# A change to a kernel

A Trainium2 kernel in raw Bass. Each change is traced through the code before it is run; then its result is given, and at the end why.

## The inputs

From the reference program:

~~~python
D_MODEL = 2048
BATCH = 1
SEQ = 256
DEPTH = 2
CHUNK = 64
N_META = 16
ROPE_THETA = 500000.0
NORM_EPS = 1e-5
N_A_LAYERS = DEPTH // 2
N_B_LAYERS = DEPTH - N_A_LAYERS
A_HEADS = 8
A_HEAD_DIM = D_MODEL // (2 * A_HEADS)
A_ROT = A_HEAD_DIM // 4
A_QBLOCK = 128
B_HEAD_DIM = 64
B_Q_HEADS = D_MODEL // B_HEAD_DIM
B_KV_HEADS = 4
B_GROUP = B_Q_HEADS // B_KV_HEADS
B_ROT = B_HEAD_DIM // 4
WINDOW = 128
WINDOW_CHUNKS = WINDOW // CHUNK
DEPTH_2 = 1
Q_BLOCK = 128
SB_HEAD_DIM = 128
SB_WIDTH = D_MODEL // 4
SB_HEADS = SB_WIDTH // SB_HEAD_DIM
FOX_HEAD_DIM = 128
FOX_WIDTH = D_MODEL // 4
FOX_HEADS = FOX_WIDTH // FOX_HEAD_DIM
RWKV_HEAD_DIM = 64
RWKV_WIDTH = D_MODEL // 2
RWKV_HEADS = RWKV_WIDTH // RWKV_HEAD_DIM
DECAY_LORA = 64
AAA_LORA = 64
GATE_LORA = 160
RWKV_IN = 3 * RWKV_WIDTH + DECAY_LORA + AAA_LORA + GATE_LORA
N_BRANCHES = 3
N_IN = 3 * SB_WIDTH + 3 * FOX_WIDTH + FOX_HEADS + RWKV_IN + N_BRANCHES * D_MODEL
D_FF = 4 * D_MODEL
RMS_EPS = 1e-6
def setup_inputs(seed=0):
    out = dict(first_inputs(seed))
    for name, value in second_inputs(seed + 1).items():
        if name != "x":
            out[name + "_2"] = value
    return out
def setup_inputs(seed=0):
    import zlib
    import numpy as np
    out = dict(_drawn_inputs(seed))
    spreads = {}
    factors = {'a_lambda_k2': 3.162,
     'a_subln': 4.431,
     'kv_norm': 8.0,
     'b_norm': 8.0,
     'b_sinks': 8.0,
     'rwkv_k_k_2': 51.884,
     'rwkv_ln_w_2': 2.737,
     'rwkv_ln_b_2': 25.241}
    for name, (base, spread) in spreads.items():
        noise = np.random.default_rng([zlib.crc32(name.encode()), seed]).standard_normal(out[name].shape)
        drawn = base * np.exp(spread * noise) if base else spread * noise
        out[name] = jnp.asarray(drawn.astype(out[name].dtype))
    for name, factor in factors.items():
        out[name] = (out[name] * factor).astype(out[name].dtype)
    return out
~~~

## The kernel

This version passes the check below. Parts that the changes do not touch are left out, as marked.

~~~python
from contextlib import ExitStack
import concourse.bass as bass
import numpy as np
from concourse import mybir
ALU = mybir.AluOpType
ACT = mybir.ActivationFunctionType
F32 = mybir.dt.float32
F32R = mybir.dt.float32r
AX = mybir.AxisListType
D = 2048
SEQ = 256
META = 16
NT = SEQ + META
# ... lines 14 to 36 left out
    at, n = {}, 0
    for name, size in sizes:
        at[name] = (n, n + size)
# ... lines 40 to 46 left out
C_AT, C_N = columns([("ident", 128), ("ones", 128), ("hones", 128), ("tri", 128), ("after", 128),
                     ("not_after", 128), ("future", 128), ("id64", 64), ("strict", 64), ("incl", 64), ("lev1t", 64)]
                    + [(f"lev{b}", 64) for b in LEVELS]
                    + [("reset", 512), ("cos_a", META + NT), ("sin_a", META + NT), ("cos_b", NT), ("sin_b", NT),
                       ("low", 128), ("high", 128), ("neg", 64), ("sel", 4 * 128)])
class Steps:
    def __init__(self, sem, names):
        self.sem, self.per = sem, len(names)
        self.at_ = {n: k + 1 for k, n in enumerate(names)}
        assert len(self.at_) == self.per
        self.now = 0
    def step(self, name):
        self.now += 1
        if self.at_[name] != self.now:
            raise ValueError(f"step {name} out of order, at {self.now}")
        self.now %= self.per
        return 1
    def at(self, name, i=0):
        return self.at_[name] + self.per * i
# ... lines 66 to 77 left out
def build(nc, w, x, params, consts, lora, rows, out, spill):
    with ExitStack() as ctx:
        def sb(name, shape, dtype=F32):
            return ctx.enter_context(nc.sbuf_tensor(name, shape, dtype))
# ... lines 82 to 86 left out
        P = sb("P", [128, P_N])
        xT = sb("xT", [128, KT, NT])
        hh, hl = sb("hh", [128, KT, NT], F32R), sb("hl", [128, KT, NT], F32R)
        og = sb("og", [128, KT, NT])
        st = sb("st", [128, 64])
        eps = sb("eps", [128, 6])
        ARENA = nc.sbuf_bytes_remaining // 4 - 8
# ... lines 94 to 99 stand in the diff
            pass
        PAIR = 2 * KT * SEQ
        ps = ctx.enter_context(nc.psum_tensor("ps", [128, 8, 512], F32))
        def c(name, rows=128):
            a, b = C_AT[name]
            return C[0:rows, a:b]
        def p(name, k=0, rows=128):
            return P[0:rows, P_AT[name][0] + k:P_AT[name][0] + k + 1]
        def carve(sizes):
            got, at = {}, 0
            for name, *shape in sizes:
                n = int(np.prod(shape))
                v = arena[:, at:at + n]
                if len(shape) == 2:
                    v = v.rearrange("p (a b) -> p a b", a=shape[0])
                got[name] = v
                at += n
            if at > ARENA:
                raise ValueError(f"arena: {at} of {ARENA}")
            return got
# ... lines 120 to 125 left out
        def phase(name, **steps):
            return {e: Steps(sem(f"{name}_{e}"), s.split()) for e, s in steps.items()}
# ... lines 128 to 140 left out
        def tile(pe, phase_name, t, i, per, parts, n, m=128, ready=None, late=()):
# ... lines 142 to 144 left out
            for acc, rh, rl, kts in parts:
                for kt in kts:
# ... lines 147 to 153 left out
                    nc.tensor.matmul(acc[0:m, 0:n], wh[:, slot, kt, 0:m], rl[:, kt, 0:n],
                                     start=False, stop=False)
            for acc, rh, rl, kts in parts:
# ... lines 157 to 162 left out
        def token_tile(pe, q, ahead, k, accs, rh, rl, late=()):
            slot = q % 2
            high, low = (x[:, slot, :, :].rearrange("p (k c) n -> p k (c n)", k=4) for x in (wh, wl))
# ... lines 166 to 168 left out
            for j in range(4):
                for b, acc in enumerate(accs):
                    tokens = slice(128 * b, 128 * b + 128)
                    nc.tensor.matmul(acc, rh[:, 4 * k + j, tokens], high[:, j, :], start=(k == 0 and j == 0),
                                     stop=False)
                    nc.tensor.matmul(acc, rl[:, 4 * k + j, tokens], high[:, j, :], start=False, stop=False)
            for j in range(4):
                if j % 2 == 0:
                    pe.wait_ge(lo_done, 2 * q + j // 2 + 1 + 2 * ahead)
                for b, acc in enumerate(accs):
                    tokens = slice(128 * b, 128 * b + 128)
                    ins = nc.tensor.matmul(acc, rh[:, 4 * k + j, tokens], low[:, j, :], start=False,
# ... lines 181 to 183 left out
        def opening(pe, phase_name, acc, rh, rl, n, split, t=0):
            q = FIRST[phase_name] + t
            pe.wait_ge(hi_done, q + 1)
            for kts in (range(12), range(12, KT)):
                for kt in kts:
# ... lines 189 to 191 left out
                    nc.tensor.matmul(acc[:, 0:n], wh[:, q % 2, kt, :], rl[:, kt, 0:n], start=False, stop=False)
# ... lines 193 to 198 left out
        def opening_two(pe, phase_name, accs, rh, rl, n, split):
            for kts in (range(12), range(12, KT)):
                for t, acc in enumerate(accs):
                    q = FIRST[phase_name] + t
                    pe.wait_ge(hi_done, q + 1)
                    for kt in kts:
# ... lines 205 to 207 left out
                        nc.tensor.matmul(acc[:, 0:n], wh[:, q % 2, kt, :], rl[:, kt, 0:n], start=False, stop=False)
# ... lines 209 to 215 left out
        def opening_by_quarter(pe, phase_name, accs, rh, rl, n, split):
            first_ = FIRST[phase_name]
            def high(t, kts):
                for kt in kts:
                    nc.tensor.matmul(accs[t][:, 0:n], wh[:, (first_ + t) % 2, kt, :], rh[:, kt, 0:n], start=(kt == 0),
                                     stop=False)
                    nc.tensor.matmul(accs[t][:, 0:n], wh[:, (first_ + t) % 2, kt, :], rl[:, kt, 0:n], start=False,
                                     stop=False)
            def low(t, kts):
# ... lines 225 to 232 left out
            for k in range(2):
                pe.wait_ge(split.V.sem, split.V.at(f"l{k}"))
                high(0, range(4 * k, 4 * k + 4))
            low(0, range(8))
            pe.wait_ge(hi_done, first_ + 2)
            high(1, range(8))
            pe.wait_ge(split.V.sem, split.V.at("l2"))
            high(0, range(8, 12))
            low(0, range(8, 12))
            high(1, range(8, 12))
            low(1, range(12))
            pe.wait_ge(split.V.sem, split.V.at("l3"))
            high(0, range(12, KT))
            low(0, range(12, KT)).then_inc(tile_done, 1)
            high(1, range(12, KT))
            low(1, range(12, KT)).then_inc(tile_done, 1)
        def part(pe, phase_name, t, k, acc, rh, rl, n):
# ... lines 250 to 253 left out
            if k < 4:
                for kt in range(4 * k, 4 * k + 4):
                    nc.tensor.matmul(acc[:, 0:n], wh[:, slot, kt, :], rh[:, kt, 0:n], start=(kt == 0), stop=False)
                    ins = nc.tensor.matmul(acc[:, 0:n], wh[:, slot, kt, :], rl[:, kt, 0:n], start=False, stop=False)
# ... lines 258 to 265 left out
        def mm(o, lhsT, rhs, start=True, stop=True):
            return nc.tensor.matmul(o, lhsT, rhs, start=start, stop=stop)
# ... lines 268 to 330 left out
        class Factor:
# ... lines 332 to 344 left out
            def dve_col(self, eng):
# ... lines 346 to 355 left out
                eng.wait_ge(self.A.sem, self.A.at("root"))
                nc.vector.reciprocal(self.col, self.col)\
                    .then_inc(V.sem, V.step("col"))
            def act(self, eng):
                eng.wait_ge(self.V.sem, self.V.at("meta"))
                nc.scalar.activation(self.col, self.col, ACT.Sqrt)\
                    .then_inc(self.A.sem, self.A.step("root"))
# ... lines 363 to 368 left out
        class TwoNorms:
# ... lines 370 to 415 left out
            def dve_col(self, eng):
                V = self.V
                eng.wait_ge(self.T.sem, self.T.at("sum"))
                nc.vector.tensor_scalar(self.col[:, 0:2], self.means[:, 0:2], 1e-5, None, ALU.add)\
                    .then_inc(V.sem, V.step("v1"))
                eng.wait_ge(V.sem, V.at("v1"))
# ... lines 422 to 424 left out
                eng.wait_ge(self.A.sem, self.A.at("root"))
                nc.vector.reciprocal(self.col, self.col)\
                    .then_inc(V.sem, V.step("col"))
            def act_root(self, eng):
                eng.wait_ge(self.V.sem, self.V.at("v2"))
                nc.scalar.activation(self.col, self.col, ACT.Sqrt)\
                    .then_inc(self.A.sem, self.A.step("root"))
            def pe_all(self, eng):
                eng.wait_ge(self.V.sem, self.V.at("col"))
                for k in range(4):
                    ins = mm(self.running[:, 128 * k:128 * k + 128], self.col[:, k:k + 1].to_broadcast([128, 128]),
                             c("ident"))
# ... lines 437 to 443 left out
            def dve_pair(self, eng):
# ... lines 445 to 456 left out
                def rest(k):
                    f = slice(4 * k, 4 * k + 4)
                    eng.wait_ge(A.sem, A.at(f"n{k}"))
                    nc.vector.tensor_tensor(hl[:, f, 0:n], self.normed(k), hh[:, f, 0:n].bitcast(F32), ALU.subtract)\
# ... lines 461 to 480 left out
        class Quarters:
            size = 4
            class V:
                pass
# ... lines 485 to 488 left out
        class Product:
            def __init__(self, name, units, rhs, n, dst, add, split, after=None):
                self.split, self.after = split, after
                self.units, self.rhs, self.n, self.dst, self.add = units, rhs, n, dst, add
                self.V = phase(name, v=" ".join(f"t{t}" for t in range(8)))["v"]
            def high(self, eng, t, quarters):
# ... lines 495 to 503 left out
            def low(self, eng, t, quarters):
# ... lines 505 to 514 left out
            def ends_two(self, eng):
                eng.wait_ge(SB["v"].sem, SB["v"].at("gate", STEPS_B - 1))
                self.low(eng, 0, range(3))
                self.high(eng, 1, range(3))
                self.low(eng, 1, range(3))
                for t in range(2):
                    self.high(eng, t, range(3, 4))
                    self.low(eng, t, range(3, 4)).then_inc(tile_done, 1)
# ... lines 523 to 576 left out
                    if t:
                        early.dve(eng, t - 1)
                early.dve(eng, 15)
        SI = phase("start", a="h0 h1 h2 h3 h4 h5 q0 q1 q2 q3",
                   v=f"l0 l1 hi l2 l3 a0 a1 a2 f1 s{KT - 1} rs ck cm sk sm qs ns")
        squares_a = arena[:, ARENA - 16 * NT:ARENA].rearrange("p (k a n) -> p k a n", k=4, a=4)
        class Tokens:
# ... lines 584 to 597 stand in the diff
        ROOT = 40
        BLOCK1, META_Q = 144, 416
        lam_steps = phase("lam", v="prod1 prod2 diff neg", t="sum", a="exp")
        def lam_pe(pe):
            pe.wait_ge(lam_steps["v"].sem, lam_steps["v"].at("prod2"))
            mm(ps[:, 6, 0:2], c("ones"), st[:, LAM + 1:LAM + 3])\
                .then_inc(lam_steps["t"].sem, lam_steps["t"].step("sum"))
        def lam_act(act):
            act.wait_ge(lam_steps["t"].sem, lam_steps["t"].at("sum"))
            nc.scalar.activation(st[:, LAM + 3:LAM + 5], ps[:, 6, 0:2], ACT.Exp)\
                .then_inc(lam_steps["a"].sem, lam_steps["a"].step("exp"))
        def lam_products(dve):
            V = lam_steps["v"]
            for k in range(2):
                nc.vector.tensor_tensor(st[:, LAM + 1 + k:LAM + 2 + k], p("lam", 2 * k), p("lam", 2 * k + 1),
                                               ALU.mult)\
                    .then_inc(V.sem, V.step(f"prod{k + 1}"))
        def lam_dve(dve):
            V = lam_steps["v"]
            dve.wait_ge(lam_steps["a"].sem, lam_steps["a"].at("exp"))
            nc.vector.tensor_tensor(st[:, LAM:LAM + 1], st[:, LAM + 4:LAM + 5], st[:, LAM + 3:LAM + 4],
                                           ALU.subtract)\
                .then_inc(V.sem, V.step("diff"))
            dve.wait_ge(V.sem, V.at("diff"))
            nc.vector.tensor_scalar(st[:, LAM:LAM + 1], st[:, LAM:LAM + 1], -LAMBDA_INIT, None, ALU.add)\
                .then_inc(V.sem, V.step("neg"))
        def start_act(act):
            A = SI["a"]
            act.wait_ge(eps_set, 7)
            nc.scalar.activation(st[:, 63:64], eps[:, 3:4], ACT.Square)
            act.wait_ge(p_in, 16)
            for k in range(3):
                act.wait_ge(x_in[k], 16)
                for kt in range(4 * k, 4 * k + 4):
                    ins = nc.scalar.activation(hh[:, kt, :], xT[:, kt, :], ACT.Copy, scale=p("a", kt))
# ... lines 633 to 642 left out
        def start_dve(dve):
# ... lines 644 to 646 left out
            def rest(k):
                for kt in range(4 * k, 4 * k + 4):
# ... lines 649 to 652 left out
                    ins = nc.vector.scalar_tensor_tensor(out=hl[:, kt, :], in0=xT[:, kt, :], scalar=p("a", kt),
                                                         in1=hh[:, kt, :].bitcast(F32), op0=ALU.mult,
                                                         op1=ALU.subtract)
# ... lines 656 to 664 left out
            for s in range(4):
                h = slice(8 * (s % 2), 8 * (s % 2) + 8)
                dve.wait_ge(hi_done, s // 2 + 1)
                nc.vector.tensor_tensor(wl[:, s // 2, h, :], raw[:, s, :, :], wh[:, s // 2, h, :].bitcast(F32),
                                        ALU.subtract)\
                    .then_inc(lo_done, 1)
            q = squares_a
            for name, ready, o, i_ in (("a0", (A.sem, A.at("q1")), q[:, 0], q[:, 1]),
# ... lines 673 to 681 left out
            nc.vector.tensor_copy(fa["rs"], factor_a.out)\
                .then_inc(V.sem, V.step("rs"))
            cos, sin = (C[:, C_AT[t][0]:C_AT[t][0] + NT] for t in ("cos_a", "sin_a"))
            for name, rows, o, table in (("c", slice(0, 128), fa["cosr"], cos), ("s", slice(0, 32), fa["sinr"], sin)):
                nc.vector.tensor_tensor(o[rows, META:NT], table[rows, META:NT], factor_a.out[rows, 0:SEQ], ALU.mult)\
                    .then_inc(V.sem, V.step(f"{name}k"))
                nc.vector.tensor_tensor(o[rows, 0:META], table[rows, 0:META], factor_a.out[rows, SEQ:NT], ALU.mult)\
                    .then_inc(V.sem, V.step(f"{name}m"))
            dve.wait_ge(factor_a.V.sem, factor_a.V.at("col"))
            nc.vector.tensor_scalar(st[:, A_QS:A_QS + 3], st[:, A_COL:A_COL + 3], SCALE_A, None, ALU.mult)\
                .then_inc(V.sem, V.step("qs"))
            nc.vector.tensor_scalar(st[:, A_NS:A_NS + 6].rearrange("p (a b) -> p a b", b=2),
                                    st[:, A_COL:A_COL + 3].unsqueeze(2).to_broadcast([128, 3, 2]), -SCALE_A, None,
# ... lines 695 to 703 left out
                ins = part(pe, "a", t, k, ps[:, t, :], hh, hl, NT)
                if k == 5:
                    ins.then_inc(tile_done, 1)
        def attn_a_sum(pe, i):
            T, V = SA["t"], SA["v"]
            pe.wait_ge(V.sem, V.at("sqs", i))
            mm(ps[:, 2, 0:NT], c("ones"), fa["sqo"][:, 0, :])\
# ... lines 711 to 717 stand in the diff
            for i in range(HEADS_A):
                for t in range(0 if i else 2, 7):
                    acc = ps[:, t % 2, :]
                    pe.wait_ge(A.sem, A.at(freed[t], i if t >= 2 else i - 1))
                    if i == 0 and t < 4:
                        for piece in range(6):
                            if (t, piece) == (2, 3):
# ... lines 725 to 735 left out
                    else:
                        for piece in range(6):
                            if piece == 3:
                                attn_a_sum(pe, i - 1)
                            ins = part(pe, "a", 8 * i, piece, acc, hh, hl, NT)
                        ins.then_inc(tile_done, 1)
                pe.wait_ge(A.sem, A.at("v1", i))
# ... lines 743 to 751 stand in the diff
                    .then_inc(T.sem, T.step("wt"))
# ... lines 753 to 766 stand in the diff
            attn_a_sum(pe, HEADS_A - 1)
            spin(4, c("ident"), 4)
        def attn_a_scores(pe, i, lower, upper):
            A, T, V = SA["a"], SA["t"], SA["v"]
            k, q = fa["k"], fa["q"]
            pe.wait_ge(V.sem, V.at("qadd", i))
            for a in range(2):
                o = ps[:, 4 + a, :]
                def scores(rows, query, keys, at):
                    return nc.tensor.matmul(o[rows, at + keys.start:at + keys.stop], q[:, a, query], k[:, a, keys],
# ... lines 777 to 781 left out
                ins = scores(slice(0, META), slice(256, NT), slice(0, META), META_Q)
            ins\
                .then_inc(T.sem, T.step("scores"))
            pe.wait_ge(A.sem, A.at("v1", i))
            if i:
                pe.wait_ge(V.sem, V.at("var", i - 1))
            for tok in range(2):
                for d in range(2):
                    nc.tensor.transpose(ps[:, 2, 256 * tok + 128 * d:256 * tok + 128 * d + 128],
                                        fa["vT"][:, d, 128 * tok:128 * tok + 128], c("ident"))
            for d in range(2):
                ins = nc.tensor.transpose(ps[0:META, 3, 128 * d:128 * d + 128], fa["vT"][:, d, 256:NT], c("ident"))
            ins\
                .then_inc(T.sem, T.step("vt"))
        def attn_a_act(act):
            A, T, V = SA["a"], SA["t"], SA["v"]
            for i in range(HEADS_A):
                ends = i == HEADS_A - 1
                for t in range(2):
# ... lines 801 to 803 left out
                    nc.scalar.activation(fa["k"][:, t, 0:META], ps[:, t, 256:NT], ACT.Copy)
                    nc.scalar.activation(fa["k"][:, t, META:NT], ps[:, t, 0:256], ACT.Copy)\
# ... lines 806 to 810 left out
                for t in range(2):
                    act.wait_ge(tile_done, done("a", 8 * i + 2 + t))
                    nc.scalar.activation(fa["q"][:, t, :], ps[:, t, 0:NT], ACT.Copy)\
                        .then_inc(A.sem, A.step(f"q{t}"))
                    round_weights(act, "a", 8 * i + t + 4)
                for d in range(2):
                    act.wait_ge(tile_done, done("a", 8 * i + 4 + d))
                    if i:
                        act.wait_ge(T.sem, T.at("vt", i - 1))
# ... lines 820 to 825 stand in the diff
                def e(n, rows, o, s):
                    nc.scalar.activation(o, s, ACT.Exp, bias=st[0:rows, A_NB + n:A_NB + n + 1],
                                         scale=st[0:rows, A_QS + n // 2:A_QS + n // 2 + 1],
                                         accum_out=st[0:rows, A_RS + n:A_RS + n + 1])\
                        .then_inc(A.sem, A.step(f"e{n}"))
                for a in range(2):
                    e(a, 128, fa["p0"][:, a, :], ps[:, 4 + a, 0:BLOCK1])
                for a in range(2):
                    e(2 + a, 128, fa["p1"][:, a, :], ps[:, 4 + a, BLOCK1:META_Q])
                for a in range(2):
                    e(4 + a, META, fa["pm"][0:META, a, :], ps[0:META, 4 + a, META_Q:META_Q + META])
                act.wait_ge(V.sem, V.at("gm0", i))
                nc.scalar.activation(fa["ga"][:, 0, :], ps[:, 0, 0:NT], ACT.Silu)\
# ... lines 839 to 845 stand in the diff
                    .then_inc(A.sem, A.step("g1"))
                if ends:
                    split_ao.quarter_act(act, V, V.at("og1", 1), 0)
                    act.wait_ge(eps_set, 6)
                    nc.scalar.activation(st[:, ROOT:ROOT + 1], eps[:, 3:4], ACT.Sqrt)
                else:
                    round_weights(act, "a", 8 * i + 9)
                act.wait_ge(T.sem, T.at("pv", i))
                nc.scalar.activation(fa["sqo"], ps[:, 6:8, 0:NT], ACT.Square)\
                    .then_inc(A.sem, A.step("sqo"))
# ... lines 856 to 859 left out
                nc.scalar.activation(fa["rstd"], fa["rstd"], ACT.Sqrt)\
                    .then_inc(A.sem, A.step("root"))
            round_weights(act, "a_out", 1)
            split_ao.quarter_act(act, V, V.at("og1", HEADS_A - 1), 3)
        def attn_a_dve(dve):
            A, T, V = SA["a"], SA["t"], SA["v"]
            swap = [(r + 16) % 32 for r in range(32)]
            p0, p1, pm = fa["p0"], fa["p1"], fa["pm"]
            def turn_k(i):
                x, sh = fa["k"], fa["sh"][0:32, 0:2]
                dve.wait_ge(A.sem, A.at("k1", i))
                nc.vector.stream_shuffle(sh, x[0:32], swap)\
                    .then_inc(V.sem, V.step("kshuf"))
                dve.wait_ge(V.sem, V.at("kshuf", i))
                nc.vector.tensor_tensor(sh, sh, fa["sinr"][0:32].unsqueeze(1).to_broadcast([32, 2, NT]), ALU.mult)\
                    .then_inc(V.sem, V.step("ksin"))
                nc.vector.tensor_tensor(x, x, fa["cosr"].unsqueeze(1).to_broadcast([128, 2, NT]), ALU.mult)\
                    .then_inc(V.sem, V.step("kcos"))
                dve.wait_ge(V.sem, V.at("kcos", i))
                nc.vector.tensor_tensor(x[0:32], x[0:32], sh, ALU.add)\
                    .then_inc(V.sem, V.step("kadd"))
            def turn_q(i):
                x, xc, sh = fa["q"][0:32], fa["xc"][0:32, 2:4], fa["sh"][0:32, 2:4]
                cos, sin = (C[0:32, o + META:o + META + NT].unsqueeze(1).to_broadcast([32, 2, NT])
                            for o in (C_AT["cos_a"][0], C_AT["sin_a"][0]))
                dve.wait_ge(A.sem, A.at("q1", i))
                nc.vector.tensor_tensor(xc, x, cos, ALU.mult)\
                    .then_inc(V.sem, V.step("qcos"))
                nc.vector.stream_shuffle(sh, x, swap)\
                    .then_inc(V.sem, V.step("qshuf"))
                dve.wait_ge(V.sem, V.at("qshuf", i))
                nc.vector.tensor_tensor(sh, sh, sin, ALU.mult)\
                    .then_inc(V.sem, V.step("qsin"))
                dve.wait_ge(V.sem, V.at("qsin", i))
                nc.vector.tensor_tensor(x, xc, sh, ALU.add)\
                    .then_inc(V.sem, V.step("qadd"))
            def gate(i, d):
# ... lines 897 to 902 stand in the diff
                ends = i == HEADS_A - 1
                turn_k(i)
                turn_q(i)
                dve.wait_ge(T.sem, T.at("scores", i))
                dve.wait_ge(SN.sem, SN.at("high"))
                nc.vector.tensor_reduce(st[:, 0:2], ps[:, 4:6, 0:BLOCK1], AX.X, ALU.max)\
                    .then_inc(V.sem, V.step("mx0"))
                nc.vector.tensor_reduce(st[:, 2:4], ps[:, 4:6, BLOCK1:META_Q], AX.X, ALU.max)\
                    .then_inc(V.sem, V.step("mx1"))
                nc.vector.tensor_reduce(st[0:META, 4:6], ps[0:META, 4:6, META_Q:META_Q + META], AX.X, ALU.max)\
                    .then_inc(V.sem, V.step("mxm"))
                dve.wait_ge(V.sem, V.at("mxm", i))
# ... lines 915 to 927 stand in the diff
                dve.wait_ge(V.sem, V.at("rr", i))
                odd = st[:, A_RR:A_RR + 6].rearrange("p (a b) -> p a b", b=2)[:, :, 1]
                nc.vector.tensor_scalar(odd, odd, st[:, LAM:LAM + 1], None, ALU.mult)\
                    .then_inc(V.sem, V.step("rl"))
                dve.wait_ge(V.sem, V.at("rl", i))
                for n, (w_, rows) in enumerate(((p0, 128), (p1, 128), (pm, META))):
                    r = A_RR + 2 * n
                    s = "01m"[n]
                    nc.vector.tensor_scalar(w_[0:rows, 0, :], w_[0:rows, 0, :], st[0:rows, r:r + 1], None, ALU.mult)\
                        .then_inc(V.sem, V.step(f"n{s}"))
                    dve.wait_ge(V.sem, V.at(f"n{s}", i))
                    nc.vector.scalar_tensor_tensor(
                        out=w_[0:rows, 0, :], in0=w_[0:rows, 1, :], scalar=st[0:rows, r + 1:r + 2],
                        in1=w_[0:rows, 0, :], op0=ALU.mult, op1=ALU.add)\
# ... lines 942 to 949 stand in the diff
                dve.wait_ge(A.sem, A.at("sqo", i))
                nc.vector.tensor_tensor(fa["sqo"][:, 0, :], fa["sqo"][:, 0, :], fa["sqo"][:, 1, :], ALU.add)\
                    .then_inc(V.sem, V.step("sqs"))
                dve.wait_ge(T.sem, T.at("osum", i))
                nc.vector.tensor_scalar(fa["rstd"], ps[:, 2, 0:NT], 1.0 / 256, eps[:, 0:1], ALU.mult, ALU.add)\
                    .then_inc(V.sem, V.step("var"))
                if ends:
                    split_ao.quarter_dve(dve, 1)
                dve.wait_ge(A.sem, A.at("root", i))
                nc.vector.reciprocal(fa["rstd"], fa["rstd"])\
# ... lines 960 to 963 left out
                for d in range(2):
                    nc.vector.scalar_tensor_tensor(
                        out=fa["o"][:, d, :], in0=ps[:, 6 + d, 0:NT], scalar=p("subln", d), in1=fa["rstd"],
                        op0=ALU.mult, op1=ALU.mult)\
                        .then_inc(V.sem, V.step(f"o{d}"))
                dve.wait_ge(A.sem, A.at("g1", i))
                for d in range(2):
                    dve.wait_ge(V.sem, V.at(f"o{d}", i))
                    nc.vector.scalar_tensor_tensor(
                        out=og[:, 2 * i + d, :], in0=fa["o"][:, d, :], scalar=1.0 - LAMBDA_INIT,
                        in1=fa["ga"][:, d, :], op0=ALU.mult, op1=ALU.mult)\
# ... lines 975 to 978 left out
        early_kv = Early("early_kv", "kv", (kh, kl), NT, a_out.blocks(),
                         carve([("pair", 2 * KT * NT), ("y", 2, NT), ("sq", 2, NT), ("acc", NT)]))
        factor_b = Factor("factor_b", early_kv, 0, 44)
        YB = phase("gain_b", a="y0 y1 y2 y3")["a"]
        split_b = Split("split_b", og, (hh, hl), SEQ)
        split_bo = Split("split_bo", og, (gh, gl), SEQ)
        SK = phase("kv", a="c0 c1 k10 m10 k11 m11", t="vt",
                   v="rs cosr sinr shuf rsin rcos radd k00 m00 k01 m01 v2 v3 neg0 neg1 neg2 neg3 neg4 ns v table")
        STEPS_B = 4 * GROUPS_B
        SQ = phase("b_q", a="q", v="rcos shuf rsin radd")
        SB = phase("attn_b", a="e0 e1 e2 e3 es wx g", t="sc wt pv",
                   v="ma mb nb sn den rr p0 p1 p2 p3 w2 gate o")
        f2 = carve([("pair", 2 * KT * NT), ("rs", NT), ("cosr", NT), ("sinr", NT), ("kd", 4, NT), ("v2", 5, 256), ("q", 2, 256), ("sh", 256), ("xc", 256),
                    ("p0", 6, 64), ("p1", 10, 64), ("wx", 512), ("w2", 512), ("gb", 2, 256), ("stb", 32), ("ns", 32),
# ... lines 993 to 1010 left out
        def kd_copy(eng_copy, steps, h, e):
            to = f2["kd"][64 * h:64 * h + 64].rearrange("p (a b) n -> p a b n", b=2)[:, :, e, :]
            of = f2["kv"][64 * e:64 * e + 64, 0:2, :]
            eng_copy(to[:, :, META:NT], of[:, :, 0:SEQ]).then_inc(steps.sem, steps.step(f"k{h}{e}"))
            eng_copy(to[:, :, 0:META], of[:, :, SEQ:NT]).then_inc(steps.sem, steps.step(f"m{h}{e}"))
        def kv_act(act):
            A, V = SK["a"], SK["v"]
            def gain(k):
                for kt in range(4 * k, 4 * k + 4):
                    ins = nc.scalar.activation(og[:, kt, 0:SEQ], xT[:, kt, 0:SEQ], ACT.Copy, scale=p("b", kt))
# ... lines 1021 to 1037 left out
        def kv_dve(dve):
            A, V = SK["a"], SK["v"]
            swap = [r ^ 8 if r < 16 else r for r in range(32)]
            x, sh = f2["kv"][:, 0:2, :], f2["ksh"]
# ... lines 1042 to 1054 left out
            nc.vector.stream_shuffle(sh, x, swap)\
                .then_inc(V.sem, V.step("shuf"))
            dve.wait_ge(V.sem, V.at("shuf"))
            nc.vector.tensor_tensor(sh, sh, both(f2["sinr"]), ALU.mult)\
# ... lines 1059 to 1062 left out
            nc.vector.tensor_tensor(x, x, sh, ALU.add)\
# ... lines 1064 to 1074 left out
            for k, (rows, at) in enumerate((((0, 128), (0, 48)), ((0, 128), (192, 240)), ((0, 64), (128, 192)),
                                          ((0, 64), (448, 512)), ((64, 128), (256, 320)))):
                nc.vector.memset(ps[rows[0]:rows[1], 2:4, at[0]:at[1]], NEG)\
                    .then_inc(V.sem, V.step(f"neg{k}"))
        def turn_kv(pe):
            pe.wait_ge(SK["v"].sem, SK["v"].at("v3"))
            kv = f2["kv"]
            for b in range(5):
                keys = slice(64 * b - 64, 64 * b) if b else slice(NT - 64, NT)
                for k in range(2):
                    for a in range(2):
                        at = 256 * (b % 2) + 128 * k
                        ins = mm(ps[64 * a:64 * a + 64, 4 + b // 2, at:at + 128], kv[:, 2 + k, keys], c("ident"))
            ins\
                .then_inc(SK["t"].sem, SK["t"].step("vt"))
        def attn_b_pe(pe):
            A, T, V = SB["a"], SB["t"], SB["v"]
            q, kd, v2, p0, p1 = f2["q"], f2["kd"], f2["v2"], f2["p0"], f2["p1"]
# ... lines 1093 to 1099 left out
            for s in range(STEPS_B):
                g, ends = s // 4, s == STEPS_B - 1
                pe.wait_ge(SQ["v"].sem, SQ["v"].at("radd", s))
                if s:
                    pe.wait_ge(A.sem, A.at("e3", s - 1))
                halves = [(slice(64 * a, 64 * a + 64), 2 + a) for a in range(2)]
                for rows, at, keys, to in ((slice(0, 64), 0, slice(0, 80), 48), (slice(64, 128), 64, slice(0, 144), 48),
# ... lines 1107 to 1194 left out
        def attn_b_dve(dve):
            A, T, V = SB["a"], SB["t"], SB["v"]
            stb, p0, p1 = f2["stb"], f2["p0"], f2["p1"]
# ... lines 1198 to 1207 left out
                nc.vector.tensor_tensor(f2["sh"], f2["sh"], sine, ALU.mult)\
                    .then_inc(Q.sem, Q.step("rsin"))
                dve.wait_ge(Q.sem, Q.at("rsin", s))
                nc.vector.tensor_tensor(x, product, f2["sh"], ALU.add)\
# ... lines 1212 to 1216 left out
            dve.wait_ge(SK["t"].sem, SK["t"].at("vt"))
# ... lines 1218 to 1224 left out
            for s in range(STEPS_B):
# ... lines 1226 to 1236 left out
                nc.vector.scalar_tensor_tensor(out=s4(B_NB), in0=s4(B_MX), scalar=-SCALE_B, in1=neg_sink,
                                               op0=ALU.mult, op1=ALU.min)\
                    .then_inc(V.sem, V.step("nb"))
                dve.wait_ge(V.sem, V.at("nb", s))
# ... lines 1241 to 1246 left out
                nc.vector.reciprocal(stb[:, B_RR:B_RR + 4], stb[:, B_RR:B_RR + 4])\
                    .then_inc(V.sem, V.step("rr"))
                dve.wait_ge(V.sem, V.at("rr", s))
                for k in range(4):
                    w_ = (p0 if k < 2 else p1).rearrange("p (b a) n -> p b a n", a=2)[:, :, k % 2, :]
# ... lines 1252 to 1390 left out
                nc.tensor.transpose(ps[:, h, 0:128], pr[:, h, 0:128], c("ident"))
                nc.tensor.transpose(ps[:, h, 128:256], pr[:, h, 128:256], c("ident"))
                ins = nc.tensor.transpose(ps[:, h, 256:384], pr[:, h, 256:384], c("ident"))
# ... lines 1394 to 1400 left out
        def zz_act(act):
# ... lines 1402 to 1437 left out
            act.wait_ge(T.sem, T.at("v0"))
            nc.scalar.activation(vv[:, 0:4, :], ybank, ACT.Copy)\
                .then_inc(A.sem, A.step("va"))
# ... lines 1441 to 1490 left out
            act.wait_ge(V.sem, V.at("nb"))
# ... lines 1492 to 1499 left out
            act.wait_ge(T.sem, T.at("v1"))
# ... lines 1501 to 1507 left out
        def zz_dve(dve):
# ... lines 1509 to 1567 left out
            nc.vector.tensor_reduce(st[:, F_MX:F_MX + 4], ps[:, 0:4, 0:128], AX.X, ALU.max)\
                .then_inc(V.sem, V.step("mx0"))
            nc.vector.tensor_reduce(st[:, F_MX + 4:F_MX + 8], ps[:, 0:4, 128:384], AX.X, ALU.max)\
                .then_inc(V.sem, V.step("mx1"))
            dve.wait_ge(V.sem, V.at("mx1"))
            nc.vector.tensor_scalar(st[:, F_NB:F_NB + 8], st[:, F_MX:F_MX + 8], -1.0, None, ALU.mult)\
                .then_inc(V.sem, V.step("nb"))
            dve.wait_ge(A.sem, A.at("x7"))
            nc.vector.reciprocal(st[:, F_RR:F_RR + 8], st[:, F_RS:F_RS + 8])\
                .then_inc(V.sem, V.step("rr"))
            dve.wait_ge(V.sem, V.at("rr"))
            for h in H4:
                for k, s_ in enumerate((slice(0, 128), slice(128, 384))):
                    q = 4 * k + h
                    w_ = fz["p"][:, h, s_]
# ... lines 1583 to 1630 left out
        def halves():
# ... lines 1632 to 1706 left out
        def gate_out(act, i, t):
# ... lines 1708 to 1719 left out
            else:
# ... lines 1721 to 1726 left out
                nc.scalar.activation(tmp[z_][:, p_, :], acc, ACT.Copy,
                                     scale=om[:, 2 * i + 2 + p_, "rkv".index(z_):"rkv".index(z_) + 1])\
# ... lines 1729 to 1758 left out
        def rwkv_pe(pe):
# ... lines 1760 to 1785 left out
            for i in range(ROUNDS):
# ... lines 1787 to 1842 left out
                pe.wait_ge(A.sem, A.at("vT", i))
# ... lines 1844 to 1897 left out
        def rwkv_act(act):
# ... lines 1899 to 1920 left out
            for i in range(ROUNDS):
# ... lines 1922 to 1924 left out
                for p_ in range(2):
                    w_ = ps[:, 0, 256 * p_:256 * p_ + 256]
# ... lines 1927 to 1948 left out
                nc.scalar.activation(in_pairs(fr["vT"]), ps[:, 2:4, 0:256], ACT.Copy)\
                    .then_inc(A.sem, A.step("vT"))
# ... lines 1951 to 1981 left out
                nc.scalar.activation(ps[:, 4, :], ps[:, 4, :], ACT.Sqrt, bias=eps[:, 2:3], scale=1.0 / 64)\
                    .then_inc(A.sem, A.step("root"))
# ... lines 1984 to 1990 left out
        def rwkv_dve(dve):
# ... lines 1992 to 2023 left out
            for i in range(ROUNDS):
                dve.wait_ge(A.sem, A.at("w1", i))
# ... lines 2026 to 2104 left out
                dve.wait_ge(A.sem, A.at("vT", i))
# ... lines 2106 to 2153 left out
                dve.wait_ge(A.sem, A.at("root", i))
# ... lines 2155 to 2308 left out
        def mlp_opening(pe):
            A, V = SX["a"], SX["v"]
            first_ = FIRST["mlp"]
            def high(k):
# ... lines 2313 to 2323 left out
            def low(k):
# ... lines 2325 to 2363 left out
        def mix_act(act):
# ... lines 2365 to 2375 left out
                    act.wait_ge(V.sem, V.at("both"))
# ... lines 2377 to 2384 left out
            nc.scalar.activation(fx["col"], fx["col"], ACT.Sqrt)\
                .then_inc(A.sem, A.step("root"))
# ... lines 2387 to 2400 left out
        def mix_dve(dve):
            A, T, V = SX["a"], SX["t"], SX["v"]
            a, b = (P_AT[g][0] for g in ("mix_post", "mlp_pre"))
            nc.vector.tensor_tensor(fx["both"], P[:, a:a + KT], P[:, b:b + KT], ALU.mult)\
                .then_inc(V.sem, V.step("both"))
# ... lines 2406 to 2418 left out
            dve.wait_ge(A.sem, A.at("root"))
# ... lines 2420 to 2480 left out
        def mlp_act(act):
# ... lines 2482 to 2490 left out
            def body(i):
# ... lines 2492 to 2515 left out
                if i == 1:
                    act.wait_ge(SN2["t"].sem, SN2["t"].at("sum"))
                    act.dma_start(row, rows).then_inc(row_in, 16)
# ... lines 2519 to 2526 left out
            nc.scalar.activation(fx["col"], fx["col"], ACT.Sqrt)\
                .then_inc(SO["a"].sem, SO["a"].step("root"))
        def mlp_dve(dve):
# ... lines 2530 to 2620 left out
            dve.wait_ge(O.sem, O.at("root"))
# ... lines 2622 to 2676 left out
        def _(dve):
            for k, value in enumerate((1e-5, 1e-6, 64e-5, 1.0)):
                nc.vector.memset(eps[:, k:k + 1], value).then_inc(eps_set, 1)
            nc.vector.memset(st[:, :], 1.0).then_inc(eps_set, 1)
# ... lines 2681 to 2772 left out
def lay_out(w):
# ... lines 2774 to 2782 left out
    def put_rows(m):
        nonlocal n
        for fb in range(4):
            for k in range(4):
                rows = m[512 * k:512 * k + 512, 512 * fb:512 * fb + 512]
# ... lines 2788 to 2852 left out
    def cols(name, v, k=0):
        v = np.asarray(v).reshape(-1)
        rows = min(128, len(v))
# ... lines 2856 to 2893 left out
~~~

## The check

Each version is built for the chip and then run in the instruction-level simulator with its race detector on. The run must end, and the outputs must be finite and agree with the reference within bounds. A version can fail by a data race, a semaphore race, a deadlock, NaN or inf, wrong values, a read of memory that it has not written, or a refusal by the build. The simulator fills memory that was never written with NaN and refuses most reads of bytes that still belong to an earlier tile. The race detector takes semaphore waits and drains, with what follows from them, as order. Queue order serves between TensorE's matmuls and transposes, except in the row-tile case below; on another engine it does not order a compute instruction's write after an earlier compute instruction's read, whatever the distance. It also counts as data races, when nothing orders them, two engines on one PSUM bank and 32-partition quadrant, reads included; two matmuls from different row tiles of one tiling mode into one bank and quadrant; and two Pool instructions in which different Q7 cores both read or both write the same 16 partitions, the cores being counted from each operand's start partition. A wait on an engine's compute instruction covers its earlier compute instructions. Most reads of SBUF or PSUM bytes last written under another tensor's name are refused, padding included.

## Change 1, to the kernel above

~~~diff
--- before.py
+++ after.py
@@ -94,6 +94,8 @@
         with nc.sbuf_tensor("arena", [128, ARENA], F32) as arena:
             pass
         with nc.sbuf_tensor("kh", [128, KT, NT], F32R) as kh, nc.sbuf_tensor("kl", [128, KT, NT], F32R) as kl:
+            pass
+        with nc.sbuf_tensor("va", [128, 2560 + 2 * NT], F32R) as va:
             pass
         gh, gl = sb("gh", [128, KT, SEQ], F32R), sb("gl", [128, KT, SEQ], F32R)
         with nc.sbuf_tensor("uh", [128, KT, SEQ], F32R) as uh, nc.sbuf_tensor("ul", [128, KT, SEQ], F32R) as ul:
@@ -584,14 +586,17 @@
             V, sum, n = SI["v"], squares_a[:, 0, 0, :], NT
         factor_a = Factor("factor_a", Tokens, 0, 30)
         SA = phase("attn_a",
-                   a="k0 k1 q0 q1 v0 v1 e0 e1 e2 e3 e4 e5 g0 wT g1 sqo root",
+                   a="k0 k1 q0 q1 v0 v1 vh0 vh1 vh2 e0 e1 e2 e3 e4 e5 g0 wT g1 sqo root",
                    t="scores vt wt pv osum",
-                   v="kshuf ksin kcos kadd qcos qshuf qsin qadd mx0 mx1 mxm nb v0 v vm rr rl n0 w0 n1 w1 nm wm gm0 wTm gm1 sqs "
+                   v="kshuf ksin kcos kadd qcos qshuf qsin qadd mx0 mx1 mxm nb v0 v vm rr rl n0 w0 n1 w1 nm wm gm0 wTm wTml wTl gm1 sqs "
                      "var rstd o0 o1 og0 og1")
-        SN = phase("never", v="low high")["v"]
-        fa = carve([("k", 2, NT), ("q", 2, NT), ("sh", 4, NT), ("xc", 4, NT), ("vT", 2, NT), ("v", 3, 256),
-                    ("ga", 2, NT), ("p0", 2, 144), ("p1", 2, NT), ("pm", 2, META), ("wT", 384), ("wTm", NT),
+        SN = phase("never", v="zero0 zero1 low high")["v"]
+        fa = carve([("halves", 2560 + 2 * NT), ("k", 2, NT), ("q", 2, NT), ("sh", 4, NT), ("xc", 4, NT), ("vT", 2, NT),
+                    ("ga", 2, NT), ("p0", 2, 144), ("p1", 2, NT), ("pm", 2, META),
                     ("sqo", 2, NT), ("rstd", NT), ("o", 2, NT), ("rs", NT), ("cosr", NT), ("sinr", NT)])
+        vs = [va[:, 768 * k:768 * k + 768].rearrange("p (a b) -> p a b", a=3) for k in range(2)]
+        wts = [va[:, 1536 + 512 * k:2048 + 512 * k] for k in range(2)]
+        wms = [va[:, 2560 + NT * k:2560 + NT * k + NT] for k in range(2)]
         A_MX, A_NB, A_RS, A_RR = 0, 6, 12, 18
         LAM = 24
         A_COL, A_NS, A_QS = 30, 33, 48
@@ -711,7 +716,7 @@
                 .then_inc(T.sem, T.step("osum"))
         def attn_a_pe(pe):
             A, T, V = SA["a"], SA["t"], SA["v"]
-            k, q, v, p0, p1, pm = fa["k"], fa["q"], fa["v"], fa["p0"], fa["p1"], fa["pm"]
+            p0, p1, pm = fa["p0"], fa["p1"], fa["pm"]
             freed = ("g0", "g1", "k0", "k1", "q0", "q1", "v0", "v1")
             lower, upper = slice(0, 64), slice(64, 128)
             start_pe(pe)
@@ -743,9 +748,9 @@
                 for piece in range(4):
                     part(pe, "a", 8 * i + 7, piece, ps[:, 1, :], hh, hl, NT)
                 pe.wait_ge(V.sem, V.at("wm", i))
-                nc.tensor.transpose(ps[:, 2, 0:128], p0[:, 0, META:144], c("ident"))
-                nc.tensor.transpose(ps[:, 2, 128:256], p1[:, 0, META:144], c("ident"))
-                nc.tensor.transpose(ps[:, 2, 256:384], p1[:, 0, 144:NT], c("ident"))
+                nc.tensor.transpose(ps[:, 2, 0:128], p1[:, 0, 144:NT], c("ident"))
+                nc.tensor.transpose(ps[:, 2, 128:256], p0[:, 0, META:144], c("ident"))
+                nc.tensor.transpose(ps[:, 2, 256:384], p1[:, 0, META:144], c("ident"))
                 nc.tensor.transpose(ps[0:META, 3, 0:128], p0[:, 0, 0:META], c("ident"))
                 nc.tensor.transpose(ps[0:META, 3, 128:256], p1[:, 0, 0:META], c("ident"))
                 nc.tensor.transpose(ps[0:META, 3, 256:NT], pm[0:META, 0, :], c("ident", META)[:, 0:META])\
@@ -753,14 +758,16 @@
                 for piece in (4, 5):
                     ins = part(pe, "a", 8 * i + 7, piece, ps[:, 1, :], hh, hl, NT)
                 ins.then_inc(tile_done, 1)
-                pe.wait_ge(A.sem, A.at("wT", i))
-                pe.wait_ge(V.sem, V.at("wTm", i))
+                pe.wait_ge(V.sem, V.at("wTl", i))
                 for d in range(2):
                     o = ps[:, 6 + d, :]
                     f = slice(128 * d, 128 * d + 128)
-                    mm(o[:, 0:NT], v[0:META, 2, f], fa["wTm"][0:META, :], stop=False)
-                    mm(o[:, 0:256], v[:, 0, f], fa["wT"][:, 0:256], start=False, stop=False)
-                    ins = mm(o[:, 128:256], v[:, 1, f], fa["wT"][:, 256:384], start=False)
+                    for n, (v_, w_) in enumerate(((0, 0), (0, 1), (1, 0))):
+                        mm(o[:, 0:NT], vs[v_][0:META, 2, f], wms[w_][0:META, :], start=(n == 0), stop=False)
+                    for at, tok in ((256, 0), (0, 1)):
+                        for v_, w_ in ((0, 0), (0, 1), (1, 0)):
+                            ins = mm(o[:, 0:256], vs[v_][:, tok, f], wts[w_][:, at:at + 256], start=False,
+                                     stop=(tok == 1 and v_ == 1))
                 ins\
                     .then_inc(T.sem, T.step("pv"))
             spin(4, c("ident"), 4)
@@ -820,6 +827,11 @@
                     nc.scalar.activation(fa["vT"][:, d, :], ps[:, d, 0:NT], ACT.Copy)\
                         .then_inc(A.sem, A.step(f"v{d}"))
                     round_weights(act, "a", 8 * i + d + 6)
+                act.wait_ge(T.sem, T.at("vt", i))
+                for tok, rows in enumerate((128, 128, META)):
+                    src = ps[0:rows, 2 + tok // 2, 256 * (tok % 2):256 * (tok % 2) + 256]
+                    nc.scalar.activation(vs[0][0:rows, tok, :], src, ACT.Copy, scale=st[0:rows, A_COL + tok:A_COL + tok + 1])\
+                        .then_inc(A.sem, A.step(f"vh{tok}"))
                 act.wait_ge(V.sem, V.at("nb", i))
                 if i:
                     act.wait_ge(T.sem, T.at("wt", i - 1))
@@ -839,7 +851,7 @@
                     .then_inc(A.sem, A.step("g0"))
                 round_weights(act, "a", 8 * i + 8)
                 act.wait_ge(T.sem, T.at("wt", i))
-                nc.scalar.activation(fa["wT"], ps[:, 2, 0:384], ACT.Copy)\
+                nc.scalar.activation(wts[0][:, 128:512], ps[:, 2, 0:384], ACT.Copy)\
                     .then_inc(A.sem, A.step("wT"))
                 act.wait_ge(V.sem, V.at("gm1", i))
                 nc.scalar.activation(fa["ga"][:, 1, :], ps[:, 1, 0:NT], ACT.Silu)\
@@ -897,6 +909,9 @@
                 dve.wait_ge(tile_done, done("a", 8 * i + 6 + d))
                 nc.vector.tensor_tensor(ps[:, d, 0:NT], ps[:, d, 0:NT], fa["rs"], ALU.mult)\
                     .then_inc(V.sem, V.step(f"gm{d}"))
+            for k, w_ in enumerate(wts):
+                nc.vector.tensor_scalar(w_[:, 0:128], c("ident"), 0.0, None, ALU.mult)\
+                    .then_inc(SN.sem, SN.step(f"zero{k}"))
             nc.vector.memset(ps[0:64, 4:6, 80:BLOCK1], NEG).then_inc(SN.sem, SN.step("low"))
             nc.vector.memset(ps[0:64, 4:6, BLOCK1 + 208:META_Q], NEG).then_inc(SN.sem, SN.step("high"))
             for i in range(HEADS_A):
@@ -915,13 +930,13 @@
                 nc.vector.tensor_tensor(st[:, A_NB:A_NB + 6], st[:, A_MX:A_MX + 6], st[:, A_NS:A_NS + 6], ALU.mult)\
                     .then_inc(V.sem, V.step("nb"))
                 dve.wait_ge(T.sem, T.at("vt", i))
-                for tok in range(2):
-                    nc.vector.tensor_scalar(fa["v"][:, tok, :], ps[:, 2, 256 * tok:256 * tok + 256],
-                                            st[:, A_COL + tok:A_COL + tok + 1], None, ALU.mult)\
-                        .then_inc(V.sem, V.step(("v0", "v")[tok]))
-                nc.vector.tensor_scalar(fa["v"][0:META, 2, :], ps[0:META, 3, 0:256],
-                                        st[0:META, A_COL + 2:A_COL + 3], None, ALU.mult)\
-                    .then_inc(V.sem, V.step("vm"))
+                for tok, rows in enumerate((128, 128, META)):
+                    src = ps[0:rows, 2 + tok // 2, 256 * (tok % 2):256 * (tok % 2) + 256]
+                    dve.wait_ge(A.sem, A.at("vh2" if tok == 2 else "vh1", i))
+                    nc.vector.scalar_tensor_tensor(
+                        out=vs[1][0:rows, tok, :], in0=src, scalar=st[0:rows, A_COL + tok:A_COL + tok + 1],
+                        in1=vs[0][0:rows, tok, :].bitcast(F32), op0=ALU.mult, op1=ALU.subtract)\
+                        .then_inc(V.sem, V.step(("v0", "v", "vm")[tok]))
                 dve.wait_ge(A.sem, A.at("e5", i))
                 nc.vector.reciprocal(st[:, A_RR:A_RR + 6], st[:, A_RS:A_RS + 6])\
                     .then_inc(V.sem, V.step("rr"))
@@ -942,8 +957,14 @@
                         .then_inc(V.sem, V.step(f"w{s}"))
                 gate(i, 0)
                 dve.wait_ge(T.sem, T.at("wt", i))
-                nc.vector.tensor_copy(fa["wTm"][0:META, :], ps[0:META, 3, 0:NT])\
+                nc.vector.tensor_copy(wms[0][0:META, :], ps[0:META, 3, 0:NT])\
                     .then_inc(V.sem, V.step("wTm"))
+                dve.wait_ge(V.sem, V.at("wTm", i))
+                nc.vector.tensor_tensor(wms[1][0:META, :], ps[0:META, 3, 0:NT], wms[0][0:META, :].bitcast(F32), ALU.subtract)\
+                    .then_inc(V.sem, V.step("wTml"))
+                dve.wait_ge(A.sem, A.at("wT", i))
+                nc.vector.tensor_tensor(wts[1][:, 128:512], ps[:, 2, 0:384], wts[0][:, 128:512].bitcast(F32), ALU.subtract)\
+                    .then_inc(V.sem, V.step("wTl"))
                 gate(i, 1)
                 if ends:
                     split_ao.quarter_dve(dve, 0)
~~~

### Trace

1. The hunks in order.
- H1: new aliased tensor `va`, F32R, [128, 2560 + 2·272 = 3104], opened and closed like `kh`/`kl`.
- H2: ACT steps gain `vh0 vh1 vh2`; DVE steps gain `wTml wTl`; SN gains `zero0 zero1`. `fa` gains a leading `halves` of 3104 columns and loses `v`, `wT`, `wTm`. Views: `vs` at va 0:768 and 768:1536, `wts` at 1536:2048 and 2048:2560, `wms` at 2560:2832 and 2832:3104.
- H3: unused local names dropped.
- H4: the three transposes into PSUM bank 2 reordered.
- H5: PE waits only on `wTl`; the PV product into banks 6, 7 becomes nine F32R matmuls for each bank.
- H6: ACT copies banks 2, 3 into `vs[0]` after `T.at("vt", i)`.
- H7: ACT writes `wts[0][:, 128:512]`.
- H8: DVE zeroes `wts[k][:, 0:128]`.
- H9: DVE writes the remainders `vs[1]`.
- H10: DVE writes `wms[0]`, `wms[1]`, `wts[1][:, 128:512]`.

2. Aliasing. `arena` is closed at once, so `va` starts at the arena base, 3104 × 4 = 12416 bytes. `halves` reserves exactly those columns, so `fa["k"]` onward begins beyond `va`. `fa` grows by 3104 − 768 − 384 − 272 = 1680 columns. `ARENA` is not printed, so the total against it and the distance to `squares_a` (the last 4352 columns) cannot be formed. Printed columns after the change: 3104 + 544·2 + 1088·2 + 544·2 + 288 + 544 + 32 + 544 + 272 + 544 + 816 = 10496. The later `f2` carve opens with `pair` of 8704 plus `rs`, `cosr`, `sinr`, `kd`, `v2` (816 + 1088 + 1280), already 11888, so `fa` fits the arena. Overlap with `squares_a` stays unprovable from print.

3. Step order. ACT issues v0 v1, vh0..2, e0..e5, g0, wT, g1: matches the string. DVE issues gm0, wTm, wTml, wTl, gm1: matches. SN issues zero0, zero1, low, high; `SN.at("high")` becomes 4, and the fourth increment is the last memset.

4. Deadlock? ACT waits on `vt(i)` after v1(i). PE emits `vt` inside `attn_a_scores`, after `qadd(i)` and `v1(i)`, both issued before ACT's new wait. Its call site is left out, but the wait on `v1` puts it after tile 5. If it came after tile 6, that tile needs weights rounded: `round_weights(8i+6)` and `(8i+7)` precede the new wait, and `freed[6] = "v0"` does too. DVE waits vh1, vh2 after nb; ACT issues vh before waiting on nb. ACT's wT needs `wt(i)` and gm0, both before DVE's wait on wT; ACT waits gm1 only after wT. No cycle appears.

5. PSUM banks 2, 3 for V. ACT reads bank 2 at vh0, vh1 and bank 3 partitions 0:16 at vh2. DVE reads bank 2 after `A.at("vh1")` and bank 3 after `vh2`. For tok 0, 1 DVE on bank 2 may overlap ACT on bank 3: different banks. PE's next write to banks 2, 3 is the wt transposes after `V.at("wm", i)`, which covers v0, v, vm and, through them, vh2. Closed by the `wm` wait.

6. ACT's new read of `st[:, 30:33]` (A_COL). It is written by `factor_a`'s DVE reciprocal `col`. Chain for i = 0: ACT waits vt(0); PE waited qadd(0); qadd follows DVE's `col` instruction in queue, a wait on an engine's compute instruction covers its earlier compute instructions, and `start_dve` also waits `factor_a.V.at("col")`. Rows: 128 for tok 0, 1 and 16 for tok 2, the same rows the old DVE lines read. Ordered.

7. Write-after-read on `vs[0]` at head i. Readers are PV(i−1) and DVE v0..vm(i−1). ACT waits vt(i), a PE instruction after pv(i−1), so PV is covered; for i ≥ 1 PE also waited `var(i−1)`, which covers the DVE reads. `vs[1]`: DVE waits vt(i) too. PE reads them after `wTl(i)`, which follows vm(i) on DVE and `wT(i)` on ACT, later than vh2. Both directions hold at i = 0, 3 and 7.

8. Banks 2, 3 for weights. ACT reads bank 2 at wT after `wt(i)`. DVE reads bank 3 at wTm, wTml, and bank 2 only after `A.at("wT", i)`. ACT meanwhile moves to bank 1 (g1, after gm1). `wTml` reads `wms[0]` after the self-wait on wTm. Next PE writes: bank 2 by `attn_a_sum` after `sqs(i)`, bank 3 by vt(i+1) after `var(i)`; both follow wTl. Overwrites of `wts`, `wms` in head i+1 wait on wt(i+1), which follows pv(i) and var(i).

9. Zero columns. DVE writes `wts[k][:, 0:128]` = ident × 0 = 0. Is `C` loaded? `start_dve` earlier on DVE reads the cos tables in `C`; the DMA wait is left out, and whether `C` arrives in one DMA is not printed. Earlier users of va bytes 1536:2560: none printed. PE reads the zeros after `wTl(0)`, later on DVE, and `SN.at("high")` was waited. Every va column is written under `va` before its read: vs tok 2 and wms only rows 0:16, and only `[0:META]` is read.

10. Values. Old: tok 0 used wT[0:256] = [p0ᵀ keys 0:128 | p1ᵀ keys 0:128] into o[0:256]; tok 1 used p1ᵀ keys 128:256 into o[128:256]. New bank 2 = [p1 late | p0 | p1 early], copied to wts 128:512, so wts = [0 | p1 late | p0 | p1 early]. `at=256, tok=0` reads [p0 | p1 early]; `at=0, tok=1` reads [0 | p1 late]. Same sums. The terms hi·hi, hi·lo, lo·hi drop only lo·lo. `start` is set only on n = 0, which writes columns 0:272, M = 128; all later matmuls add within those columns. `stop` lands on the last matmul (tok 1, v_ 1).

11. Two row tiles into one bank? The K = 16 matmuls start at partition 0, as do the K = 128 ones, so all use row tile 0 and queue order serves. The Trainium skill, "TensorE: Matmul & The Clock Gate", takes the row position from the operands' start partition.

12. Legality. Both operands F32R, free sizes 272 and 256, even, under 512; M = 128. Producers are ACT activation and DVE ops with an F32R output. Each DVE op takes at most one PSUM input, as the Trainium skill, "PSUM — Partial Sum Buffer", requires; SBUF input and scalar start at partition 0. On F32R with K = 16 the Trainium skill does not say; no printed line refuses it.

13. Later reuse. `kh` and the `pair` region cover the same bytes; later phases write them under their own names, in lines left out, after a_out work that depends on og1(7), which follows pv(7). With `fa` shifted, the head of the arena now holds data that dies earlier, not later.

14. Weighing. No certain fault is found. The riskiest new access is DVE's read of bank 2 for `wts[1]`, closed by `dve.wait_ge(A.sem, A.at("wT", i))`, with the vh waits closing the V copy. Residual risks are a build refusal of the K = 16 F32R matmuls and unseen aliasing. The forecast is a pass.

Verdict before the run: it passes the check (chance of passing: 72 in 100).

### Result

The version passed the check. It also gave the right result on a Trainium2 chip.

## Why change 1 passed

A near version failed with a data race:

~~~text
PsumBankConflict: PSUM bank conflict (core 0): DVE READ(ps) and the earlier Activation READ(ps) both use PSUM bank 2, partitions 0-31, and nothing orders them: the earlier instruction is Activation instruction #37 and engine DVE is only synchronized with Activation instructions through #36.
Prior Instruction I-187 : ACT Activation out=[dt.float32r@va_set+256:[[3104, 128], [1, 256]]] in=[dt.float32@ps_set+1280:[[4096, 128], [1, 256]], 0, dt.float32@st_set+31:[[64, 128], [1, 1]], 0] func=ActivationFunctionType.Copy  update:S[attn_a_a]++1
[cut]
~~~

From that version to this one:

~~~diff
--- before.py
+++ after.py
@@ -933,5 +933,5 @@
                 for tok, rows in enumerate((128, 128, META)):
                     src = ps[0:rows, 2 + tok // 2, 256 * (tok % 2):256 * (tok % 2) + 256]
-                    dve.wait_ge(A.sem, A.at(f"vh{tok}", i))
+                    dve.wait_ge(A.sem, A.at("vh2" if tok == 2 else "vh1", i))
                     nc.vector.scalar_tensor_tensor(
                         out=vs[1][0:rows, tok, :], in0=src, scalar=st[0:rows, A_COL + tok:A_COL + tok + 1],
~~~

The change gives the V tiles in PSUM bank 2 a second reader. ACT copies `ps[0:rows, 2 + tok // 2, ...]` into `vs[0]`, and DVE reads the same source for `vs[1]`. Tokens 0 and 1 both lie in bank 2, columns 0:256 and 256:512, on 128 partitions. The Trainium skill, "PSUM — Partial Sum Buffer", states that two engines on one bank and quadrant collide, reads against reads and disjoint columns included; the check counts it as a race.

`dve.wait_ge(A.sem, A.at("vh2" if tok == 2 else "vh1", i))` keeps it right: DVE enters bank 2 only after both ACT copies from it, and bank 3 only after `vh2`.

The near version waited `A.at(f"vh{tok}", i)`, so for tok 0 it covered only `vh0`. The message's I-187 is the tok 1 copy: input `ps_set+1280` is 2·512 + 256, output `va_set+256`, scale `st_set+31` is A_COL + 1. It is Activation #37 and DVE was synchronized through #36, which fits `vh0`. The DVE instruction is not printed; it is likely the tok 0 `scalar_tensor_tensor`. Message and skill page agree. The near version on a chip: not run. The weights in bank 2 are guarded alike by `dve.wait_ge(A.sem, A.at("wT", i))`.

The trace in hindsight. Step 5 decided it, tying DVE's bank 2 reads to `vh1` and its bank 3 read to `vh2`. Step 14 ranked the `wT` read riskiest; the near run broke at the V copy. Three steps hold a false statement, none of which decides the verdict. Step 2 calls the overlap with `squares_a` unprovable from print, but the printed part of the `f2` carve totals 15536 columns, so `squares_a` starts at column 11184 or later, past the 10496 columns of `fa`. Step 9 says bytes where 1536:2560 are columns of `va`. Step 13 says the head of the arena now holds data that dies earlier; it held `k`, `q`, `sh` and most of `xc`, last read by `scores` or `qadd`, and now holds the halves, which PV reads later. Step 2's place for `va`, at the arena base, rested on how the allocator reuses space. Steps 4 (call site of `attn_a_scores`), 6 (placement of `dve_col`), 9 (load of `C`) and 13 rested on left-out lines. The pass settles the space, the aliasing and the build's acceptance of the K = 16 F32R matmuls, and the chip run gave the right result.

To carry over. When a change adds a second engine reading PSUM inside a loop, map each slice to its bank and check that the wait covers the other engine's last access to that bank and quadrant, not only its access to the same columns.
